# A change to a kernel

A Trainium2 kernel in raw Bass. Each change is traced through the code before it is run; then its result is given, and at the end why.

## The inputs

From the reference program:

~~~python
D_MODEL = 1024
BATCH = 1
SEQ = 256
DEPTH = 2
N_MIXERS = 2
MLA_HEADS = 8
MLA_Q_RANK = 256
MLA_KV_RANK = 256
MLA_NOPE = 128
MLA_ROPE = 64
MLA_V = 128
ROPE_THETA = 10000.0
Q_BLOCK = 128
MAX_POS_OFFSET = 2048
MLSTM_PF = 2
MLSTM_INNER = MLSTM_PF * D_MODEL
MLSTM_HEADS = 4
MLSTM_HD = MLSTM_INNER // MLSTM_HEADS
MLSTM_CONV = 4
MLSTM_QKV_BLOCK = 4
MLSTM_CHUNK = 64
N_EXPERTS = 16
N_GROUPS = 4
EXPERTS_PER_GROUP = N_EXPERTS // N_GROUPS
TOP_K = 2
EXPERT_FF = 512
DN_ALPHA = (2.0 * DEPTH) ** 0.25
DN_BETA = (8.0 * DEPTH) ** -0.25
LN_EPS = 1e-5
N_MLA_LAYERS = (DEPTH + 1) // 2
N_MLSTM_LAYERS = DEPTH // 2
kernel_name = "hybrid_mla_mlstm_grouped_moe_deepnorm"
~~~

The reference program's inputs, by name, type and shape:

~~~text
x: float32 [1, 256, 1024]
positions: int32 [1, 256]
router_w: float32 [1024, 16]
router_b: float32 [16]
mla_w_in: float32 [1, 1024, 576]
mla_g_q: float32 [1, 256]
mla_w_uq: float32 [1, 256, 1536]
mla_g_kv: float32 [1, 256]
mla_w_ukv: float32 [1, 256, 2048]
mla_w_o: float32 [1, 1024, 1024]
mlstm_w_in: float32 [1, 1024, 4096]
mlstm_conv_w: float32 [1, 4, 2048]
mlstm_conv_b: float32 [1, 2048]
mlstm_w_q: float32 [1, 512, 4, 4]
mlstm_w_k: float32 [1, 512, 4, 4]
mlstm_w_v: float32 [1, 512, 4, 4]
mlstm_w_ig: float32 [1, 6144, 4]
mlstm_b_ig: float32 [1, 4]
mlstm_w_fg: float32 [1, 6144, 4]
mlstm_b_fg: float32 [1, 4]
mlstm_g_out: float32 [1, 2048]
mlstm_skip: float32 [1, 2048]
mlstm_w_out: float32 [1, 2048, 1024]
moe_w_gate: float32 [2, 16, 1024, 512]
moe_w_up: float32 [2, 16, 1024, 512]
moe_w_down: float32 [2, 16, 512, 1024]
ln_g: float32 [2, 2, 1024]
ln_b: float32 [2, 2, 1024]
~~~

## The kernel

This version passes the check below. Parts that the changes do not touch are left out, as marked.

~~~python
from contextlib import ExitStack
import concourse.bass as bass
from concourse import mybir
F32 = mybir.dt.float32
BF16 = mybir.dt.bfloat16
I32 = mybir.dt.int32
ALU = mybir.AluOpType
ACT = mybir.ActivationFunctionType
AX = mybir.AxisListType
P = 128
D = 1024
S = 256
TC = S // P
DC = D // P
HEADS = 8
Q_RANK = KV_RANK = 256
RC = Q_RANK // P
ROPE = 64
HALF = ROPE // 2
HEADS_PER_ROPE = P // HALF
SCALE = (128 + ROPE) ** -0.5
INNER = 2048
IC = INNER // P
M_HEADS = 4
CPH = IC // M_HEADS
HD = INNER // M_HEADS
TAPS = 4
BLK = 4
EXPERTS = 16
GROUPS = 4
PER_GROUP = 4
FF = 512
FC = FF // P
PAIRS = EXPERTS // 2
SLOTS = 64
MAX_ROUNDS = S // SLOTS
ALPHA = (2.0 * 2) ** 0.25
EPS = 1e-5
DOUBLINGS = S.bit_length() - 1
FAR = 1024.0
NEG = -1e30
RING = 12
UNIT = 2048
W_IN = 0
W_UQ = W_IN + DC * 576
W_UKV = W_UQ + RC * 1536
W_O = W_UKV + RC * 2048
M_UNITS_IN = IC
M_UNITS = IC + IC // 2
TWO_PI = 6.283185307179586
PI_A = 6.28125
PI_B = 0.0019350051879882812
PI_C = TWO_PI - PI_A - PI_B
MAGIC = 1.5 * 2 ** 23
COL_GQ, COL_GKV, COL_CONVW, COL_CONVB = 0, 2, 4, 4 + TAPS * IC
COL_GOUT = COL_CONVB + IC
COL_SKIP = COL_GOUT + IC
COL_INVF = COL_SKIP + IC
COLS = COL_INVF + 1
class Steps:
    def __init__(self, engine, sem):
        self.engine, self.sem, self.n = engine, sem, 0
    def did(self, instruction):
        self.n += 1
        return instruction.then_inc(self.sem, 1)
    def settle(self):
        self.engine.wait_ge(self.sem, self.n)
def build_trunk(nc, a, out):
    with ExitStack() as ctx:
        sems = {}
        def sem(name):
            if name not in sems:
                sems[name] = ctx.enter_context(nc.semaphore(name))
            return sems[name]
        def sb(name, shape, dt=F32):
            return ctx.enter_context(nc.sbuf_tensor(name, shape, dt))
        bank = [ctx.enter_context(nc.psum_tensor(f"bank{i}", [P, 512], F32)) for i in range(8)]
        ring = sb("ring", [P, RING * UNIT])
# ... lines 79 to 82 left out
        ident = sb("ident", [P, P])
# ... lines 84 to 86 left out
        before = sb("before", [P, P])
# ... lines 88 to 91 left out
        mean_var = sb("mean_var", [P, TC, 2])
        rstd = sb("rstd", [P, TC])
        lower = sb("lower", [P, PER_GROUP, PER_GROUP])
        router_b = sb("router_b", [P, EXPERTS])
        router_w = sb("router_w", [P, DC, EXPERTS])
        gate_b = sb("gate_b", [P, 2 * M_HEADS])
        gate_w = sb("gate_w", [P, 3 * IC, 2 * M_HEADS])
        w_blocks = sb("w_blocks", [P, 3, IC, BLK])
        block_mask = sb("block_mask", [P, P // BLK])
        half_pi = sb("half_pi", [P, 1])
        eps = sb("eps", [P, 1])
        head_row = sb("head_row", [M_HEADS, M_HEADS, P])
        extra_pairs_at = sb("extra_pairs_at", [P, 4], I32)
# ... lines 105 to 107 left out
            def __init__(self):
                self.at = 0
# ... lines 110 to 121 left out
                    v = v.rearrange(f"p ({' '.join(names)}) -> p {' '.join(names)}",
                                    **dict(zip(names, shape)))
                return v
        block = ctx.enter_context(nc.Block())
        class A:
            v = Carve()
            oT = v(HEADS, S)
            ang = v(S)
            turns = v(2, S)
            posf = v(S)
            cos = v(S)
            sin = v(S)
            sq = v(2, 256)
# ... lines 135 to 147 left out
            mx = v(HEADS, 2)
            nm = v(HEADS, 2)
            sm = v(HEADS, 2)
            rc = v(HEADS, 2)
            p = v(2, 384)
            pT = v(2, 384)
            norm = qn.rearrange("p h s -> p (h s)").rearrange("p (t d) -> p t d", t=TC)
        class E:
            v = Carve()
            norm = v(TC, D)
            parts = v(3, TC, D, dt=BF16)
            rest = v(2, TC, D)
            lg = v(TC, EXPERTS)
            sc = v(TC, EXPERTS)
            sel = v(TC, EXPERTS)
            above = v(TC * GROUPS, PER_GROUP, PER_GROUP)
            tied = v(TC * GROUPS, PER_GROUP, PER_GROUP)
            rank = v(TC, EXPERTS)
            top = v(TC, EXPERTS)
# ... lines 167 to 187 left out
            hT = v(FC, 2 * SLOTS)
            ye = v(2, FF)
        class M:
            v = Carve()
            sxc = v(IC, S)
            zT = v(IC, S)
            val = v(TC, INNER)
            p = v(M_HEADS, 384)
            pre = v(TC, 2 * M_HEADS)
            fa = v(TC, M_HEADS)
            fb = v(TC, M_HEADS)
            lf = v(TC, M_HEADS)
            b = v(TC, M_HEADS)
            aa = v(TC, M_HEADS)
            mt = v(TC, M_HEADS)
# ... lines 203 to 209 left out
            w2 = v(2)
            later = v.at
            xm = v(4, S + TAPS - 1)
            cv = v(2, S)
            cv2 = v(2, S)
            xc = v(3, S)
            w3 = v(2, 3, P)
            qk = v(2, 2, S)
            vT = v(2, S)
            v.at = later
            hn = v(TC, 2 * HD)
            norm = hn
            mrow = v(2, P + S)
            ar = v(384)
            er = v(384)
# ... lines 225 to 228 left out
        LN_BANKS = (LN.mla, LN.moe, LN.mlstm, LN.moe)
        LN_STEPS = 2 * TC
        TURN_BANKS = (4, 2)
        LN_NORM = (A.norm, E.norm, M.norm, E.norm)
# ... lines 233 to 236 left out
        LANDED = ("slot{}_landed", "slot{}_landed_again")
        LANDED_BEFORE = (0, 16 * M_UNITS // RING)
        def extra_pairs(engine, layer):
            return engine.value_load(extra_pairs_at[0:1, layer:layer + 1], min_val=0,
                                     max_val=PAIRS * (MAX_ROUNDS - 1))
        def slot(u):
            return ring[:, u * UNIT:(u + 1) * UNIT]
        PROJ = [("qn", 0), ("qpe", 0), ("qn", 1), ("qpe", 1), ("qn", 2), ("kn", 0), ("qn", 3), ("kn", 1),
                ("kn", 2), ("kn", 3), ("v", 0), ("v", 1), ("v", 2), ("v", 3)]
        @block.sync
        def _(sp):
            def load(dst, src, name):
                sp.dma_start(dst, src).then_inc(sem(name), 16)
            for part in range(4):
                ks = slice(part * DC // 4, (part + 1) * DC // 4)
# ... lines 252 to 257 left out
            load(wo, a["mla_o"], "w_o_in")
            load(x_tok[:, :, :], a["x"].rearrange("(c p) d -> p c d", p=P), "x_in")
            load(ln_gb[:, :, :], a["ln"][0].partition_broadcast(P), "ln_gb_in")
            for name, dst, src in (("small", router_w[:, :, :], a["router_w"]),
                                   ("small", router_b[:, :], a["router_b"].partition_broadcast(P)),
                                   ("small", gate_b[:, :], a["gate_b"].partition_broadcast(P)),
                                   ("small", gate_w[:, :, :], a["gate_w"]),
                                   ("small", w_blocks[:, :, :, :], a["w_blocks"])):
                load(dst, src, "small_in")
            def next_ln(n):
                sp.wait_ge(sem("ln_done"), LN_STEPS * n)
                load(ln_gb[:, :, :], a["ln"][n].partition_broadcast(P), "ln_gb_in")
            def moe(layer, first_free, order=range(RING)):
                for u in order:
                    first_free(u)
                    load(slot(u), a["moe"][layer, 0, u], LANDED[layer].format(u))
                next_ln(2 * layer + 1)
                sp.wait_ge(sem(f"moe{layer}_rounds"), 1)
                extra = extra_pairs(sp, layer)
                with sp.Fori(0, extra + (PAIRS - 1)) as before_it:
                    for u in range(RING):
                        sp.wait_ge(sem(f"moe{layer}_used"), before_it * RING + (u + 1))
                        sp.dma_start(slot(u), a["moe"][layer, bass.ds((before_it + 1) % PAIRS, 1), u].rearrange("a p n -> (a p) n")
                                     ).then_inc(sem(LANDED[layer].format(u)), 16)
                return extra
            def mla_region_free(u):
                begin, end = u * UNIT, (u + 1) * UNIT
                if begin < W_UQ:
                    sp.wait_ge(sem("c_ready"), TC)
                if end > W_UQ and begin < W_O:
                    sp.wait_ge(sem("proj_made"), len(PROJ))
                if end > W_O and begin < W_O + HEADS * D:
                    sp.wait_ge(sem("y_ready"), 4)
            extra = moe(0, mla_region_free, [10, 11, *range(10)])
            def mlstm_unit_used(u):
                if u < IC // 2:
                    sp.wait_ge(sem("xm_made"), 2 * u + 2)
                elif u < IC:
                    sp.wait_ge(sem("z_made"), 2 * (u - IC // 2) + 2)
                elif u < M_UNITS - 1:
                    sp.wait_ge(sem("out_used"), u - IC + 1)
                else:
                    sp.wait_ge(sem("y_ready"), 8)
            for u in range(M_UNITS):
                if u < RING:
                    sp.wait_ge(sem("moe0_used"), extra * RING + (PAIRS - 1) * RING + u + 1)
                else:
                    mlstm_unit_used(u - RING)
# ... lines 306 to 309 left out
            for t in range(TC):
                sp.wait_ge(sem("ln_done"), 3 * LN_STEPS + 2 * t + 2)
                sp.dma_start(out.rearrange("(c p) d -> p c d", p=P)[:, t, :], x_tok[:, t, :]
                             ).then_inc(sem("stored"), 16)
            sp.wait_ge(sem("stored"), 16 * TC)
        @block.gpsimd
        def _(pool):
            own = Steps(pool, sem("pool_steps"))
            def select(dst, src, pattern, op, fill, base, mul):
                own.did(nc.gpsimd.affine_select(out=dst, in_=src, pattern=pattern, compare_op=op, fill=fill,
                                                base=base, channel_multiplier=mul))
# ... lines 321 to 342 left out
            select(block_mask[:, :], block_mask[:, :], [[BLK, P // BLK]], ALU.is_gt, 0.0, BLK, -1)
            nc.gpsimd.tensor_copy(ident_bf[:, :], ident[:, :]).then_inc(sem("consts"), 1)
            pool.wait_ge(sem("kpe_ready"), 1)
            for j in range(HEADS_PER_ROPE):
                rows = slice(j * HALF, (j + 1) * HALF)
                nc.gpsimd.tensor_copy(A.kpe_of[rows, j], A.kpe[rows]).then_inc(sem("kpe_of_ready"), 1)
            def moe(layer):
                s = f"moe{layer}_"
                for t in range(TC):
                    pool.wait_ge(sem("x_part0"), layer * TC + t + 1)
                    nc.gpsimd.tensor_tensor(E.rest[:, 0, t], x_tok[:, t], E.parts[:, 0, t], ALU.subtract
                                            ).then_inc(sem("x_rest0"), 1)
                for t in range(TC):
                    pool.wait_ge(sem("x_part1"), layer * TC + t + 1)
                    nc.gpsimd.tensor_tensor(E.rest[:, 1, t], E.rest[:, 0, t], E.parts[:, 1, t], ALU.subtract
                                            ).then_inc(sem("x_rest1"), 1)
                def gates_of(g):
                    pool.wait_ge(sem(s + "oh"), g + 1)
                    nc.gpsimd.tensor_tensor(
                        E.ohg, E.oh, E.gate_all[:, :, bass.ds(g * 2, 2)].unsqueeze(3).broadcast_to([P, TC, 2, SLOTS]),
                        ALU.mult).then_inc(sem(s + "ohg"), 1)
                gates_of(0)
                pool.wait_ge(sem(f"moe{layer}_rounds"), 1)
                extra = extra_pairs(pool, layer)
                with pool.Fori(1, extra + PAIRS) as g:
                    pool.wait_ge(sem(s + "gates_turned"), g)
                    gates_of(g)
            moe(0)
            pool.wait_ge(sem("ln_done"), 2 * LN_STEPS)
            pool.wait_ge(sem("small_in"), 16 * 5)
            for c in range(IC):
                if c >= 2:
                    pool.wait_ge(sem("qkv_made"), c - 1)
                made = nc.gpsimd.tensor_tensor(
                    M.w3[:, c % 2].rearrange("p w (g j) -> p w g j", j=BLK),
                    block_mask[:, :].unsqueeze(1).unsqueeze(3).broadcast_to([P, 3, P // BLK, BLK]),
                    w_blocks[:, :, c].unsqueeze(2).broadcast_to([P, 3, P // BLK, BLK]), ALU.mult)
                made.then_inc(sem("w3_made"), 1)
            for h in range(M_HEADS):
                cs = slice(h * CPH, (h + 1) * CPH)
                pool.wait_ge(sem("hT_taken"), (h + 1) * CPH)
                nc.gpsimd.tensor_tensor(M.zT[:, cs], M.sxc[:, cs], M.zT[:, cs], ALU.mult).then_inc(sem("u_ready"), 1)
            moe(1)
        @block.scalar
        def _(act):
            own = Steps(act, sem("act_steps"))
            def rstd_root(n, t):
                act.wait_ge(sem("ln_var"), n * TC + t + 1)
                nc.scalar.activation(rstd[:, t:t + 1], mean_var[:, t, 1:2], ACT.Sqrt, bias=eps[:, :]
                                     ).then_inc(sem("ln_root"), 1)
            def turned_x(n):
                for t in range(TC):
                    for j in range(2):
                        act.wait_ge(sem("xT_made"), LN_STEPS * n + 2 * t + j + 1)
                        nc.scalar.copy(xT[:, j * 4:j * 4 + 4, t * P:(t + 1) * P],
                                       bank[TURN_BANKS[t] + j][:, :].rearrange("p (k s) -> p k s", k=4)
                                       ).then_inc(sem("xT_ready"), 1)
# ... lines 400 to 403 left out
            own.settle()
            nc.scalar.activation(A.cos, A.cos, ACT.Sin, scale=-1.0, bias=half_pi[:, :]).then_inc(sem("rope_ready"), 1)
            for t in range(TC):
                act.wait_ge(sem("c_ready"), t + 1)
# ... lines 408 to 415 left out
            for k in range(RC):
                nc.scalar.activation(A.ckvT[:, k], bank[5][:, k * S:(k + 1) * S], ACT.Identity,
                                     scale=cols[:, COL_GKV + k:COL_GKV + k + 1]).then_inc(sem("ckvT_ready"), 1)
            def project_out(i, dst, src):
                act.wait_ge(sem("proj_made"), i + 1)
                nc.scalar.copy(dst, src).then_inc(sem("proj_by_act"), 1)
            for i, (what, j) in enumerate(PROJ):
                if i % 2 == 0:
# ... lines 424 to 444 left out
            def moe(layer):
                s = f"moe{layer}_"
                ln = 2 * layer + 1
                turned_x(2 * layer)
                for t in range(TC):
                    act.wait_ge(sem("ln_done"), 2 * layer * LN_STEPS + 2 * t + 2)
                    nc.scalar.copy(E.parts[:, 0, t], x_tok[:, t]).then_inc(sem("x_part0"), 1)
                for t in range(TC):
                    act.wait_ge(sem("x_rest0"), layer * TC + t + 1)
                    nc.scalar.copy(E.parts[:, 1, t], E.rest[:, 0, t]).then_inc(sem("x_part1"), 1)
                act.wait_ge(sem("logits"), layer + 1)
                nc.scalar.activation(E.sc, bank[6][:, 0:TC * EXPERTS].rearrange("p (t e) -> p t e", t=TC), ACT.Sigmoid
                                     ).then_inc(sem("scores"), 1)
                for t in range(TC):
                    act.wait_ge(sem("x_rest1"), layer * TC + t + 1)
                    nc.scalar.copy(E.parts[:, 2, t], E.rest[:, 1, t]).then_inc(sem("x_part2"), 1)
                def gathered(count):
                    act.wait_ge(sem(s + "gathered"), count)
                    nc.scalar.copy(E.xg[:, 4:8], bank[7][:, :].rearrange("p (k s) -> p k s", k=4)
                                   ).then_inc(sem(s + "xg_by_act"), 1)
                gathered(1)
                act.wait_ge(sem(f"moe{layer}_rounds"), 1)
                extra = extra_pairs(act, layer)
                with act.Fori(0, extra + PAIRS) as g:
                    act.wait_ge(sem(s + "used"), g * RING + DC)
                    nc.scalar.activation(E.sg, bank[4][:, :], ACT.Silu).then_inc(sem(s + "silu"), 1)
                    gathered(g + 2)
                    act.wait_ge(sem(s + "h_turned"), g + 1)
                    nc.scalar.copy(E.hT, bank[4][:, :].rearrange("p (k s) -> p k s", k=FC)
                                   ).then_inc(sem(s + "hT"), 1)
                    act.wait_ge(sem(s + "used"), g * RING + RING)
                    nc.scalar.copy(E.ye[:, 1], bank[4][:, :]).then_inc(sem(s + "ye1"), 1)
                for t in range(TC):
                    rstd_root(ln, t)
            moe(0)
            turned_x(1)
            for c in range(IC + 2):
                if c < IC:
                    act.wait_ge(sem("xm_made"), c + 1)
                    if c >= 4:
                        act.wait_ge(sem("conv_done"), c - 3)
                        act.wait_ge(sem("qkv_made"), c - 3)
                    if c == 0:
                        act.wait_ge(sem("pads"), 1)
                    nc.scalar.copy(M.xm[:, c % 4, TAPS - 1:], bank[c % 2][:, 0:S]).then_inc(sem("xm_ready"), 1)
                    act.wait_ge(sem("conv_done"), c + 1)
                    if c >= 3:
                        act.wait_ge(sem("qkv_made"), c - 2)
                    nc.scalar.activation(M.xc[:, c % 3], M.cv[:, c % 2], ACT.Silu).then_inc(sem("xc_ready"), 1)
                    act.wait_ge(sem("xc_ready"), c + 1)
                    own.did(nc.scalar.activation(M.sxc[:, c], M.xc[:, c % 3], ACT.Copy,
                                                 scale=cols[:, COL_SKIP + c:COL_SKIP + c + 1]))
                if c >= 2:
                    d = c - 2
                    act.wait_ge(sem("qkv_made"), d + 1)
                    if d >= 2:
                        act.wait_ge(sem("scored"), d - 1)
                    nc.scalar.copy(M.val[:, :, d * P:(d + 1) * P],
                                   bank[4 + d % 2][:, 0:S].rearrange("p (t n) -> p t n", t=TC)
                                   ).then_inc(sem("v_ready"), 1)
                    nc.scalar.copy(M.vT[:, d % 2], bank[4 + d % 2][:, S:2 * S]).then_inc(sem("v_ready"), 1)
            def z_silu(c):
                act.wait_ge(sem("z_made"), c + 1)
                nc.scalar.activation(M.zT[:, c], bank[c % 2][:, 0:S], ACT.Silu).then_inc(sem("z_ready"), 1)
            z_silu(0)
            z_silu(1)
            act.wait_ge(sem("pre_ready"), 1)
# ... lines 512 to 514 left out
            own.settle()
            nc.scalar.activation(M.fa, M.fb, ACT.Ln, bias=1.0).then_inc(sem("log_ready"), 1)
            for c in range(2, 8):
                z_silu(c)
            act.wait_ge(sem("m_ready"), 1)
            nc.scalar.activation(M.em, M.mt, ACT.Exp, scale=-1.0).then_inc(sem("em_ready"), 1)
            for h in range(M_HEADS):
                act.wait_ge(sem("reach_ready"), h + 1)
                nc.scalar.activation(M.er, M.ar, ACT.Exp, scale=-1.0).then_inc(sem("decay_ready"), 1)
                z_silu(8 + h)
            for h in range(M_HEADS):
                if h < 2:
                    z_silu(12 + 2 * h)
                    z_silu(13 + 2 * h)
                act.wait_ge(sem("h_var"), h + 1)
                nc.scalar.activation(M.w1, M.w2, ACT.Sqrt, bias=eps[:, :]).then_inc(sem("h_root"), 1)
            for t in range(TC):
                rstd_root(2, t)
            moe(1)
        @block.vector
        def _(dve):
            own = Steps(dve, sem("dve_steps"))
            V = nc.vector
            def layer_norm(n, t, y_made):
# ... lines 539 to 562 left out
                for hs in halves:
                    V.scalar_tensor_tensor(out=x[:, hs], in0=r[:, hs], scalar=rstd[:, t:t + 1], in1=ln_gb[:, 1, hs],
                                           op0=ALU.mult, op1=ALU.add).then_inc(sem("ln_done"), 1)
            dve.wait_ge(sem("pos_in"), 16)
            dve.wait_ge(sem("cols_in"), 16)
# ... lines 568 to 597 left out
            def rotate(src):
                ab = src.rearrange("p (b s) -> p b s", b=2)
                own.did(V.tensor_tensor(A.rt[:, 0], ab, A.cos.unsqueeze(1).broadcast_to([P, 2, S]), ALU.mult))
                return V.tensor_tensor(A.rt[:, 1], ab, A.sin.unsqueeze(1).broadcast_to([P, 2, S]), ALU.mult)
            def rotated(dst):
                own.did(V.tensor_tensor(dst[:, 0], A.rt[:, 0, 0], A.rt[:, 1, 1], ALU.subtract))
                return V.tensor_tensor(dst[:, 1], A.rt[:, 0, 1], A.rt[:, 1, 0], ALU.add)
# ... lines 605 to 649 left out
            def moe(layer):
# ... lines 651 to 653 left out
                    dve.wait_ge(sem("small_in"), 16 * 5)
# ... lines 655 to 680 left out
                def by_group(v):
                    return v.rearrange("p t (g j) -> p (t g) j", j=PER_GROUP)
# ... lines 683 to 705 left out
                def one_hot(g):
                    V.tensor_tensor(
                        E.oh, slot_no[:, :].unsqueeze(1).unsqueeze(1).broadcast_to([P, TC, 2, SLOTS]),
                        E.posm_all[:, :, bass.ds(g * 2, 2)].unsqueeze(3).broadcast_to([P, TC, 2, SLOTS]),
                        ALU.is_equal).then_inc(sem(s + "oh"), 1)
                def gathered(count):
                    dve.wait_ge(sem(s + "gathered"), count)
                    V.tensor_copy(E.xg[:, 0:4], bank[6][:, :].rearrange("p (k s) -> p k s", k=4)
                                  ).then_inc(sem(s + "xg_by_dve"), 1)
# ... lines 715 to 733 left out
                with dve.Fori(0, extra + PAIRS) as g:
# ... lines 735 to 740 left out
                    gathered(g + 2)
                    dve.wait_ge(sem(s + "used"), g * RING + DC + 2)
                    V.tensor_copy(E.ye[:, 0], bank[5][:, :]).then_inc(sem(s + "ye0"), 1)
                for t in range(TC):
                    layer_norm(ln, t, lambda t, half: dve.wait_ge(sem(s + "added"), extra * (2 * TC) + PAIRS * 2 * TC))
            moe(0)
            V.memset(M.xm[:, :, 0:TAPS - 1], 0.0).then_inc(sem("pads"), 1)
            for c in range(IC + 2):
                if c < IC:
# ... lines 750 to 767 left out
                if c >= 2:
                    d = c - 2
                    dve.wait_ge(sem("qkv_made"), d + 1)
                    if d >= 2:
                        dve.wait_ge(sem("scored"), d - 1)
                    V.tensor_copy(M.qk[:, d % 2], bank[2 + d % 2][:, :].rearrange("p (a s) -> p a s", a=2)
                                  ).then_inc(sem("qk_ready"), 1)
                if c >= 3 and (c - 3) % CPH == CPH - 1 or c == IC + 1:
                    h = (c - 3) // CPH if c <= IC else M_HEADS - 1
                    dve.wait_ge(sem("scored"), (h + 1) * CPH)
                    V.tensor_scalar(M.p[:, h], bank[6][:, 0:384], HD ** -0.5, None, ALU.mult
                                    ).then_inc(sem("s_taken"), 1)
            own.did(V.tensor_tensor(M.pre, bank[7][:, 0:16].rearrange("p (t n) -> p t n", t=TC),
                                    gate_b[:, :].unsqueeze(1).broadcast_to([P, TC, 2 * M_HEADS]), ALU.add))
            own.settle()
            V.tensor_scalar(M.lf, M.pre[:, :, M_HEADS:], 0.0, None, ALU.min).then_inc(sem("pre_ready"), 1)
            dve.wait_ge(sem("log_ready"), 1)
            V.tensor_tensor(M.lf, M.lf, M.fa, ALU.subtract).then_inc(sem("lf_ready"), 1)
            dve.wait_ge(sem("b_made"), 1)
            b_psum = bank[2][:, 0:TC * M_HEADS].rearrange("p (t n) -> p t n", t=TC)
            own.did(V.tensor_copy(M.b, b_psum))
            V.tensor_tensor(M.aa, M.pre[:, :, 0:M_HEADS], b_psum, ALU.subtract).then_inc(sem("a_ready"), 1)
            own.did(V.memset(M.mrow[0:M_HEADS, :, 0:P], 0.0))
            dve.wait_ge(sem("a_turned"), 1)
# ... lines 792 to 833 left out
                V.tensor_tensor(M.w2, M.w2, M.rd, ALU.mult).then_inc(sem("h_var"), 1)
                dve.wait_ge(sem("h_root"), h + 1)
# ... lines 836 to 840 left out
                    dve.wait_ge(sem("hn_turned"), 2 * (h - 1))
# ... lines 842 to 845 left out
                    dve.wait_ge(sem("hn_turned"), 2 * h + j + 1)
# ... lines 847 to 851 left out
                            in1=M.sxc[:, c], op0=ALU.mult, op1=ALU.add).then_inc(sem("hT_taken"), 1)
# ... lines 853 to 856 left out
        def _(pe):
# ... lines 858 to 900 left out
            pe.wait_ge(sem("kpe_of_ready"), HEADS_PER_ROPE)
# ... lines 902 to 944 left out
            def turn_x(n):
                for t in range(TC):
                    for k in range(DC):
                        if k % 4 == 0:
                            pe.wait_ge(sem("ln_done"), n * LN_STEPS + 2 * t + k // 4 + 1)
                        last = nc.tensor.transpose(bank[TURN_BANKS[t] + k // 4][:, (k % 4) * P:(k % 4) * P + P],
                                                   x_tok[:, t, k * P:(k + 1) * P], ident[:, :])
                        if k % 4 == 3:
                            last.then_inc(sem("xT_made"), 1)
            def moe(layer):
# ... lines 955 to 957 left out
                    pe.wait_ge(sem("small_in"), 16 * 5)
# ... lines 959 to 974 left out
                def gather():
                    for k in range(DC):
                        for i in range(3 * TC):
                            part, t = divmod(i, TC)
                            last = mm(bank[6 + k // 4][:, (k % 4) * P:(k % 4) * P + P],
                                      E.parts[:, part, t, k * P:(k + 1) * P],
                                      E.oh[:, t].rearrange("p a s -> p (a s)"), start=(i == 0), stop=(i == 3 * TC - 1))
                    last.then_inc(sem(s + "gathered"), 1)
# ... lines 983 to 988 left out
                with pe.Fori(0, extra + PAIRS) as g:
# ... lines 990 to 1024 left out
                    for half in range(2):
                        pe.wait_ge(sem(s + f"ye{half}"), g + 1)
                        for t in range(TC):
                            mm(bank[LN.moe[t][half]][:, :], E.gt_sb[:, t], E.ye[:, half], start=False, stop=False,
                               skip_group_check=True).then_inc(sem(s + "added"), 1)
            moe(0)
            turn_x(1)
            pe.wait_ge(sem("xT_ready"), 2 * 2 * TC)
            def unit_landed(u):
                pe.wait_ge(sem(LANDED[1].format(u % RING)), 16 * (u // RING + 1))
            def inner(c, out_bank, name):
                if c % 2 == 0:
                    unit_landed(c // 2)
                w = slot(c // 2 % RING).rearrange("p (c k n) -> p c k n", c=2, k=DC)
                for k in range(DC):
                    last = mm(out_bank[:, 0:S], w[:, c % 2, k], xT[:, k], start=(k == 0), stop=(k == DC - 1))
                last.then_inc(sem(name), 1)
            for i in range(IC + 3):
# ... lines 1043 to 1046 left out
                if 2 <= i <= IC + 1:
                    c = i - 2
                    pe.wait_ge(sem("w3_made"), c + 1)
                    pe.wait_ge(sem("xc_ready"), c + 1)
                    if c >= 2:
                        pe.wait_ge(sem("qk_ready"), c - 1)
                        pe.wait_ge(sem("v_ready"), 2 * (c - 1))
                    w3, xc, xm = M.w3[:, c % 2], M.xc[:, c % 3], M.xm[:, c % 4, TAPS - 1:]
                    mm(bank[2 + c % 2][:, 0:S], w3[:, 0], xc, start=True, stop=True)
                    mm(bank[2 + c % 2][:, S:], w3[:, 1], xc, start=True, stop=True)
                    for t in range(TC):
                        mm(bank[4 + c % 2][:, t * P:(t + 1) * P], xm[:, t * P:(t + 1) * P], w3[:, 2],
                           start=True, stop=True)
                    mm(bank[4 + c % 2][:, S:], w3[:, 2], xm, start=True, stop=True).then_inc(sem("qkv_made"), 1)
                if i >= 3:
                    c = i - 3
                    pe.wait_ge(sem("qk_ready"), c + 1)
                    pe.wait_ge(sem("v_ready"), 2 * (c + 1))
                    q, k, v = M.qk[:, c % 2, 0], M.qk[:, c % 2, 1], M.vT[:, c % 2]
                    h, first = divmod(c, CPH)
                    if h and first == 0:
                        pe.wait_ge(sem("s_taken"), h)
                    mm(bank[6][:, 0:S], k[:, 0:P], q, start=(first == 0), stop=False, skip_group_check=True)
                    mm(bank[6][:, S:S + P], k[:, P:S], q[:, P:S], start=False, stop=False, skip_group_check=True)
                    for part, src in enumerate((q, k, v)):
                        for t in range(TC):
                            last = mm(bank[7][:, t * 8:t * 8 + 8], src[:, t * P:(t + 1) * P],
                                      gate_w[:, part * IC + c], start=(c == part == t == 0), stop=False,
                                      skip_group_check=True)
                    last.then_inc(sem("scored"), 1)
            def z(c):
                if c < 2:
                    pe.wait_ge(sem("xm_ready"), IC)
                else:
                    pe.wait_ge(sem("z_ready"), c - 1)
                inner(IC + c, bank[c % 2], "z_made")
            for c in range(4):
# ... lines 1084 to 1086 left out
            mm(bank[2][:, 4:8], upto[:, :], M.lf[:, 1], start=True, stop=False)
            mm(bank[2][:, 4:8], ones[:, :], M.lf[:, 0], start=False, stop=True).then_inc(sem("b_made"), 1)
            z(4)
            pe.wait_ge(sem("a_ready"), 1)
# ... lines 1091 to 1105 left out
            def head(h):
                pe.wait_ge(sem("w_ready"), max(2, h + 1))
                if h:
                    pe.wait_ge(sem("hn_ready"), TC * h)
                else:
                    pe.wait_ge(sem("em_ready"), 1)
                vs = slice(h * HD, (h + 1) * HD)
                w = M.p[:, h]
                products = ((0, w[:, 0:P], 0, True, True), (1, w[:, P:S], 0, True, False),
                            (1, w[:, S:S + P], 1, False, True))
                for t, lhs, key, start, stop in products:
                    mm(bank[4][:, 2 * h + t:2 * h + t + 1], lhs, ones[:, 0:1], start=start, stop=stop)
                for t, lhs, key, start, stop in products:
                    last = mm(bank[2 + t][:, :], lhs, M.val[:, key, vs], start=start, stop=stop)
                last.then_inc(sem("num_made"), 1)
            def turn(h):
                pe.wait_ge(sem("hn_ready"), TC * (h + 1))
                if h == 0:
                    pe.wait_ge(sem("reach_ready"), M_HEADS)
                for j in range(2):
                    if h or j:
                        pe.wait_ge(sem("hT_taken"), 2 * (2 * h + j))
                    for cc in range(2):
                        ch = (h % 2) * HD + (2 * j + cc) * P
                        for t in range(TC):
                            last = nc.tensor.transpose(bank[5][:, cc * S + t * P:cc * S + t * P + P],
                                                       M.hn[:, t, ch:ch + P], ident[:, :])
                    last.then_inc(sem("hn_turned"), 1)
            def way_out(h):
                pe.wait_ge(sem("u_ready"), h + 1)
                if h == 0:
                    pe.wait_ge(sem("z_ready"), IC)
                    pe.wait_ge(sem("s_taken"), M_HEADS)
                for j in range(CPH // 2):
                    unit_landed(IC + h * CPH // 2 + j)
                for t in range(TC):
                    for half in range(2):
                        for c in range(h * CPH, (h + 1) * CPH):
                            u = IC + c // 2
                            w = slot(u % RING).rearrange("p (c n) -> p c n", c=2)
                            last = mm(bank[LN.mlstm[t][half]][:, :], M.zT[:, c, t * P:(t + 1) * P],
                                      w[:, c % 2, half * 512:half * 512 + 512], start=(c == 0), stop=(c == IC - 1),
                                      skip_group_check=True)
                            if (t, half) == (TC - 1, 1) and c % 2 and c < IC - 1:
                                last.then_inc(sem("out_used"), 1)
                        if h == M_HEADS - 1:
                            last.then_inc(sem("y_ready"), 1)
            head(0)
            z(12)
            z(13)
            turn(0)
            z(14)
            z(15)
            for h in range(M_HEADS):
                if h:
                    turn(h)
                if h + 1 < M_HEADS:
                    head(h + 1)
                if h:
                    way_out(h - 1)
            way_out(M_HEADS - 1)
            moe(1)
def build(nc, shapes):
    a = {name: nc.dram_tensor(f"in_{name}", shape, dt, kind="ExternalInput").ap()
         for name, (shape, dt) in shapes.items()}
    out = nc.dram_tensor("out", (S, D), F32, kind="ExternalOutput").ap()
    build_trunk(nc, a, out)
def kernel(**inputs):
# ... lines 1174 to 1176 left out
    def get(name):
        return np.asarray(inputs[name])
    def columns(v):
        return v.reshape(-1, P).T
# ... lines 1181 to 1193 left out
    arrays["cols"] = np.concatenate([
# ... lines 1195 to 1197 left out
        np.tile(inv_freq, P // HALF)[:, None]], 1)
    arrays["ln"] = np.stack([get("ln_g"), get("ln_b")], 2).reshape(4, 2, D)
    arrays["router_w"] = get("router_w").reshape(DC, P, EXPERTS).transpose(1, 0, 2)
    arrays["router_b"] = get("router_b")
    arrays["gate_b"] = np.concatenate([get("mlstm_b_ig")[0], get("mlstm_b_fg")[0]])
    arrays["gate_w"] = np.concatenate([get("mlstm_w_ig")[0], get("mlstm_w_fg")[0]], -1
                                      ).reshape(3 * IC, P, 2 * M_HEADS).transpose(1, 0, 2)
    arrays["w_blocks"] = np.stack([get(f"mlstm_w_{n}")[0].reshape(IC, P, BLK).transpose(1, 0, 2) for n in "qkv"], 1)
    up = np.stack([get("moe_w_gate"), get("moe_w_up")]).reshape(2, 2, PAIRS, 2, DC, P, FF)
    up = up.transpose(1, 2, 4, 5, 0, 3, 6).reshape(2, PAIRS, DC, P, UNIT)
    down = get("moe_w_down").reshape(2, PAIRS, 2, 2, 2, P, 2, 512)
    down = down.transpose(0, 1, 6, 3, 5, 4, 2, 7).reshape(2, PAIRS, 4, P, UNIT)
    arrays["moe"] = np.concatenate([up, down], 2)
# ... lines 1211 to 1219 left out
~~~

## The check

Each version is built for the chip and then run in the instruction-level simulator with its race detector on. The run must end, and the outputs must be finite and agree with the reference within bounds. A version can fail by a data race, a semaphore race, a deadlock, NaN or inf, wrong values, a read of memory that it has not written, or a refusal by the build. The simulator fills memory that was never written with NaN and refuses most reads of bytes that still belong to an earlier tile. The race detector takes semaphore waits and drains, with what follows from them, as order. Queue order serves between TensorE's matmuls and transposes, except in the row-tile case below; on another engine it does not order a compute instruction's write after an earlier compute instruction's read, whatever the distance. It also counts as data races, when nothing orders them, two engines on one PSUM bank and 32-partition quadrant, reads included; two matmuls from different row tiles of one tiling mode into one bank and quadrant; and two Pool instructions in which different Q7 cores both read or both write the same 16 partitions, the cores being counted from each operand's start partition. A wait on an engine's compute instruction covers its earlier compute instructions. Most reads of SBUF or PSUM bytes last written under another tensor's name are refused, padding included.

## Change 1, to the kernel above

~~~diff
--- before.py
+++ after.py
@@ -51,6 +51,7 @@
 PI_A = 6.28125
 PI_B = 0.0019350051879882812
 PI_C = TWO_PI - PI_A - PI_B
+V_COLS = P + 2 * M_HEADS
 MAGIC = 1.5 * 2 ** 23
 COL_GQ, COL_GKV, COL_CONVW, COL_CONVB = 0, 2, 4, 4 + TAPS * IC
 COL_GOUT = COL_CONVB + IC
@@ -95,7 +96,8 @@
         router_b = sb("router_b", [P, EXPERTS])
         router_w = sb("router_w", [P, DC, EXPERTS])
         gate_b = sb("gate_b", [P, 2 * M_HEADS])
-        gate_w = sb("gate_w", [P, 3 * IC, 2 * M_HEADS])
+        gate_qk = sb("gate_qk", [P, IC, 2 * M_HEADS])
+        gate_v = sb("gate_v", [P, IC, 2 * M_HEADS])
         w_blocks = sb("w_blocks", [P, 3, IC, BLK])
         block_mask = sb("block_mask", [P, P // BLK])
         half_pi = sb("half_pi", [P, 1])
@@ -125,7 +127,6 @@
         block = ctx.enter_context(nc.Block())
         class A:
             v = Carve()
-            oT = v(HEADS, S)
             ang = v(S)
             turns = v(2, S)
             posf = v(S)
@@ -151,12 +152,15 @@
             rc = v(HEADS, 2)
             p = v(2, 384)
             pT = v(2, 384)
+            oT = v(HEADS, S)
+            gate_w = ring[:, (RING - 1) * UNIT:(RING - 1) * UNIT + 3 * IC * BLK * 2 * M_HEADS].rearrange(
+                "p (w c j n) -> p w c j n", w=3, c=IC, j=BLK)
             norm = qn.rearrange("p h s -> p (h s)").rearrange("p (t d) -> p t d", t=TC)
         class E:
             v = Carve()
-            norm = v(TC, D)
             parts = v(3, TC, D, dt=BF16)
             rest = v(2, TC, D)
+            norm = v(TC, D)
             lg = v(TC, EXPERTS)
             sc = v(TC, EXPERTS)
             sel = v(TC, EXPERTS)
@@ -191,8 +195,9 @@
             v = Carve()
             sxc = v(IC, S)
             zT = v(IC, S)
-            val = v(TC, INNER)
+            val = v(TC, IC, V_COLS)
             p = v(M_HEADS, 384)
+            gv = v(TC, 2 * M_HEADS)
             pre = v(TC, 2 * M_HEADS)
             fa = v(TC, M_HEADS)
             fb = v(TC, M_HEADS)
@@ -213,9 +218,8 @@
             cv = v(2, S)
             cv2 = v(2, S)
             xc = v(3, S)
-            w3 = v(2, 3, P)
+            w3 = v(2, 2 * P + V_COLS)
             qk = v(2, 2, S)
-            vT = v(2, S)
             v.at = later
             hn = v(TC, 2 * HD)
             norm = hn
@@ -261,7 +265,7 @@
             for name, dst, src in (("small", router_w[:, :, :], a["router_w"]),
                                    ("small", router_b[:, :], a["router_b"].partition_broadcast(P)),
                                    ("small", gate_b[:, :], a["gate_b"].partition_broadcast(P)),
-                                   ("small", gate_w[:, :, :], a["gate_w"]),
+                                   ("small", A.gate_w, a["gate_w"]),
                                    ("small", w_blocks[:, :, :, :], a["w_blocks"])):
                 load(dst, src, "small_in")
             def next_ln(n):
@@ -288,6 +292,8 @@
                     sp.wait_ge(sem("proj_made"), len(PROJ))
                 if end > W_O and begin < W_O + HEADS * D:
                     sp.wait_ge(sem("y_ready"), 4)
+                if u == RING - 1:
+                    sp.wait_ge(sem("gate_w_made"), 1)
             extra = moe(0, mla_region_free, [10, 11, *range(10)])
             def mlstm_unit_used(u):
                 if u < IC // 2:
@@ -346,6 +352,21 @@
             for j in range(HEADS_PER_ROPE):
                 rows = slice(j * HALF, (j + 1) * HALF)
                 nc.gpsimd.tensor_copy(A.kpe_of[rows, j], A.kpe[rows]).then_inc(sem("kpe_of_ready"), 1)
+            pool.wait_ge(sem("small_in"), 16 * 5)
+            pool.wait_ge(sem("kpe_of_ready"), HEADS_PER_ROPE)
+            own.did(nc.gpsimd.tensor_tensor(A.gate_w, A.gate_w, w_blocks[:, :, :, :].unsqueeze(4).broadcast_to(
+                [P, 3, IC, BLK, 2 * M_HEADS]), ALU.mult))
+            own.settle()
+            def add(dst, x, y):
+                own.did(nc.gpsimd.tensor_tensor(dst, x, y, ALU.add))
+            add(A.gate_w[:, :, :, 0], A.gate_w[:, :, :, 0], A.gate_w[:, :, :, 1])
+            add(A.gate_w[:, :, :, 2], A.gate_w[:, :, :, 2], A.gate_w[:, :, :, 3])
+            own.settle()
+            add(A.gate_w[:, 0:2, :, 0], A.gate_w[:, 0:2, :, 0], A.gate_w[:, 0:2, :, 2])
+            add(gate_v[:, :, :], A.gate_w[:, 2, :, 0], A.gate_w[:, 2, :, 2])
+            own.settle()
+            nc.gpsimd.tensor_tensor(gate_qk[:, :, :], A.gate_w[:, 0, :, 0], A.gate_w[:, 1, :, 0], ALU.add
+                                    ).then_inc(sem("gate_w_made"), 1)
             def moe(layer):
                 s = f"moe{layer}_"
                 for t in range(TC):
@@ -369,18 +390,20 @@
                     gates_of(g)
             moe(0)
             pool.wait_ge(sem("ln_done"), 2 * LN_STEPS)
-            pool.wait_ge(sem("small_in"), 16 * 5)
             for c in range(IC):
                 if c >= 2:
                     pool.wait_ge(sem("qkv_made"), c - 1)
+                own.did(nc.gpsimd.tensor_copy(M.w3[:, c % 2, 3 * P:], gate_v[:, c]))
                 made = nc.gpsimd.tensor_tensor(
-                    M.w3[:, c % 2].rearrange("p w (g j) -> p w g j", j=BLK),
+                    M.w3[:, c % 2, 0:3 * P].rearrange("p (w g j) -> p w g j", w=3, j=BLK),
                     block_mask[:, :].unsqueeze(1).unsqueeze(3).broadcast_to([P, 3, P // BLK, BLK]),
                     w_blocks[:, :, c].unsqueeze(2).broadcast_to([P, 3, P // BLK, BLK]), ALU.mult)
                 made.then_inc(sem("w3_made"), 1)
-            for h in range(M_HEADS):
-                cs = slice(h * CPH, (h + 1) * CPH)
-                pool.wait_ge(sem("hT_taken"), (h + 1) * CPH)
+                own.settle()
+            for i in range(IC // 2):
+                cs = slice(2 * i, 2 * i + 2)
+                pool.wait_ge(sem("hT_taken"), 2 * i + 2)
+                pool.wait_ge(sem("z_ready"), 2 * i + 2)
                 nc.gpsimd.tensor_tensor(M.zT[:, cs], M.sxc[:, cs], M.zT[:, cs], ALU.mult).then_inc(sem("u_ready"), 1)
             moe(1)
         @block.scalar
@@ -497,12 +520,9 @@
                 if c >= 2:
                     d = c - 2
                     act.wait_ge(sem("qkv_made"), d + 1)
-                    if d >= 2:
-                        act.wait_ge(sem("scored"), d - 1)
-                    nc.scalar.copy(M.val[:, :, d * P:(d + 1) * P],
-                                   bank[4 + d % 2][:, 0:S].rearrange("p (t n) -> p t n", t=TC)
+                    nc.scalar.copy(M.val[:, :, d],
+                                   bank[4 + d % 2][:, 0:TC * V_COLS].rearrange("p (t n) -> p t n", t=TC)
                                    ).then_inc(sem("v_ready"), 1)
-                    nc.scalar.copy(M.vT[:, d % 2], bank[4 + d % 2][:, S:2 * S]).then_inc(sem("v_ready"), 1)
             def z_silu(c):
                 act.wait_ge(sem("z_made"), c + 1)
                 nc.scalar.activation(M.zT[:, c], bank[c % 2][:, 0:S], ACT.Silu).then_inc(sem("z_ready"), 1)
@@ -523,11 +543,11 @@
                 nc.scalar.activation(M.er, M.ar, ACT.Exp, scale=-1.0).then_inc(sem("decay_ready"), 1)
                 z_silu(8 + h)
             for h in range(M_HEADS):
+                act.wait_ge(sem("h_var"), h + 1)
+                nc.scalar.activation(M.w1, M.w2, ACT.Sqrt, bias=eps[:, :]).then_inc(sem("h_root"), 1)
                 if h < 2:
                     z_silu(12 + 2 * h)
                     z_silu(13 + 2 * h)
-                act.wait_ge(sem("h_var"), h + 1)
-                nc.scalar.activation(M.w1, M.w2, ACT.Sqrt, bias=eps[:, :]).then_inc(sem("h_root"), 1)
             for t in range(TC):
                 rstd_root(2, t)
             moe(1)
@@ -777,8 +797,12 @@
                     dve.wait_ge(sem("scored"), (h + 1) * CPH)
                     V.tensor_scalar(M.p[:, h], bank[6][:, 0:384], HD ** -0.5, None, ALU.mult
                                     ).then_inc(sem("s_taken"), 1)
-            own.did(V.tensor_tensor(M.pre, bank[7][:, 0:16].rearrange("p (t n) -> p t n", t=TC),
-                                    gate_b[:, :].unsqueeze(1).broadcast_to([P, TC, 2 * M_HEADS]), ALU.add))
+            dve.wait_ge(sem("v_ready"), IC)
+            own.did(V.tensor_reduce(M.gv, M.val[:, :, :, P:].rearrange("p t c n -> p t n c"), AX.X, ALU.add))
+            own.settle()
+            own.did(V.tensor_tensor(M.gv, M.gv, bank[7][:, 0:16].rearrange("p (t n) -> p t n", t=TC), ALU.add))
+            own.settle()
+            own.did(V.tensor_tensor(M.pre, M.gv, gate_b[:, :].unsqueeze(1).broadcast_to([P, TC, 2 * M_HEADS]), ALU.add))
             own.settle()
             V.tensor_scalar(M.lf, M.pre[:, :, M_HEADS:], 0.0, None, ALU.min).then_inc(sem("pre_ready"), 1)
             dve.wait_ge(sem("log_ready"), 1)
@@ -1050,30 +1074,29 @@
                     pe.wait_ge(sem("xc_ready"), c + 1)
                     if c >= 2:
                         pe.wait_ge(sem("qk_ready"), c - 1)
-                        pe.wait_ge(sem("v_ready"), 2 * (c - 1))
+                        pe.wait_ge(sem("v_ready"), c - 1)
+                    if c == 0:
+                        pe.wait_ge(sem("gate_w_made"), 1)
                     w3, xc, xm = M.w3[:, c % 2], M.xc[:, c % 3], M.xm[:, c % 4, TAPS - 1:]
-                    mm(bank[2 + c % 2][:, 0:S], w3[:, 0], xc, start=True, stop=True)
-                    mm(bank[2 + c % 2][:, S:], w3[:, 1], xc, start=True, stop=True)
+                    mm(bank[2 + c % 2][:, 0:S], w3[:, 0:P], xc, start=True, stop=True)
+                    mm(bank[2 + c % 2][:, S:], w3[:, P:2 * P], xc, start=True, stop=True)
                     for t in range(TC):
-                        mm(bank[4 + c % 2][:, t * P:(t + 1) * P], xm[:, t * P:(t + 1) * P], w3[:, 2],
-                           start=True, stop=True)
-                    mm(bank[4 + c % 2][:, S:], w3[:, 2], xm, start=True, stop=True).then_inc(sem("qkv_made"), 1)
+                        mm(bank[7][:, t * 8:t * 8 + 8], xc[:, t * P:(t + 1) * P], gate_qk[:, c],
+                           start=(c == t == 0), stop=False, skip_group_check=True)
+                    for t in range(TC):
+                        last = mm(bank[4 + c % 2][:, t * V_COLS:(t + 1) * V_COLS], xm[:, t * P:(t + 1) * P],
+                                  w3[:, 2 * P:], start=True, stop=True)
+                    last.then_inc(sem("qkv_made"), 1)
                 if i >= 3:
                     c = i - 3
                     pe.wait_ge(sem("qk_ready"), c + 1)
-                    pe.wait_ge(sem("v_ready"), 2 * (c + 1))
-                    q, k, v = M.qk[:, c % 2, 0], M.qk[:, c % 2, 1], M.vT[:, c % 2]
+                    q, k = M.qk[:, c % 2, 0], M.qk[:, c % 2, 1]
                     h, first = divmod(c, CPH)
                     if h and first == 0:
                         pe.wait_ge(sem("s_taken"), h)
                     mm(bank[6][:, 0:S], k[:, 0:P], q, start=(first == 0), stop=False, skip_group_check=True)
-                    mm(bank[6][:, S:S + P], k[:, P:S], q[:, P:S], start=False, stop=False, skip_group_check=True)
-                    for part, src in enumerate((q, k, v)):
-                        for t in range(TC):
-                            last = mm(bank[7][:, t * 8:t * 8 + 8], src[:, t * P:(t + 1) * P],
-                                      gate_w[:, part * IC + c], start=(c == part == t == 0), stop=False,
-                                      skip_group_check=True)
-                    last.then_inc(sem("scored"), 1)
+                    mm(bank[6][:, S:S + P], k[:, P:S], q[:, P:S], start=False, stop=False, skip_group_check=True
+                       ).then_inc(sem("scored"), 1)
             def z(c):
                 if c < 2:
                     pe.wait_ge(sem("xm_ready"), IC)
@@ -1109,30 +1132,29 @@
                     pe.wait_ge(sem("hn_ready"), TC * h)
                 else:
                     pe.wait_ge(sem("em_ready"), 1)
-                vs = slice(h * HD, (h + 1) * HD)
+                if h == 0:
+                    pe.wait_ge(sem("v_ready"), IC)
                 w = M.p[:, h]
                 products = ((0, w[:, 0:P], 0, True, True), (1, w[:, P:S], 0, True, False),
                             (1, w[:, S:S + P], 1, False, True))
                 for t, lhs, key, start, stop in products:
                     mm(bank[4][:, 2 * h + t:2 * h + t + 1], lhs, ones[:, 0:1], start=start, stop=stop)
                 for t, lhs, key, start, stop in products:
-                    last = mm(bank[2 + t][:, :], lhs, M.val[:, key, vs], start=start, stop=stop)
+                    last = mm(bank[2 + t][:, :], lhs, M.val[:, key, h * CPH:(h + 1) * CPH, 0:P], start=start, stop=stop)
                 last.then_inc(sem("num_made"), 1)
-            def turn(h):
+            def turn(h, j):
                 pe.wait_ge(sem("hn_ready"), TC * (h + 1))
-                if h == 0:
+                if h == j == 0:
                     pe.wait_ge(sem("reach_ready"), M_HEADS)
-                for j in range(2):
-                    if h or j:
-                        pe.wait_ge(sem("hT_taken"), 2 * (2 * h + j))
-                    for cc in range(2):
-                        ch = (h % 2) * HD + (2 * j + cc) * P
-                        for t in range(TC):
-                            last = nc.tensor.transpose(bank[5][:, cc * S + t * P:cc * S + t * P + P],
-                                                       M.hn[:, t, ch:ch + P], ident[:, :])
-                    last.then_inc(sem("hn_turned"), 1)
+                else:
+                    pe.wait_ge(sem("hT_taken"), 2 * (2 * h + j))
+                for cc in range(2):
+                    ch = (h % 2) * HD + (2 * j + cc) * P
+                    for t in range(TC):
+                        last = nc.tensor.transpose(bank[5][:, cc * S + t * P:cc * S + t * P + P],
+                                                   M.hn[:, t, ch:ch + P], ident[:, :])
+                last.then_inc(sem("hn_turned"), 1)
             def way_out(h):
-                pe.wait_ge(sem("u_ready"), h + 1)
                 if h == 0:
                     pe.wait_ge(sem("z_ready"), IC)
                     pe.wait_ge(sem("s_taken"), M_HEADS)
@@ -1141,6 +1163,8 @@
                 for t in range(TC):
                     for half in range(2):
                         for c in range(h * CPH, (h + 1) * CPH):
+                            if t == half == 0 and c % 2 == 0:
+                                pe.wait_ge(sem("u_ready"), c // 2 + 1)
                             u = IC + c // 2
                             w = slot(u % RING).rearrange("p (c n) -> p c n", c=2)
                             last = mm(bank[LN.mlstm[t][half]][:, :], M.zT[:, c, t * P:(t + 1) * P],
@@ -1153,17 +1177,23 @@
             head(0)
             z(12)
             z(13)
-            turn(0)
+            turn(0, 0)
+            head(1)
+            turn(0, 1)
             z(14)
             z(15)
-            for h in range(M_HEADS):
-                if h:
-                    turn(h)
-                if h + 1 < M_HEADS:
-                    head(h + 1)
-                if h:
-                    way_out(h - 1)
-            way_out(M_HEADS - 1)
+            turn(1, 0)
+            head(2)
+            turn(1, 1)
+            way_out(0)
+            turn(2, 0)
+            head(3)
+            turn(2, 1)
+            way_out(1)
+            turn(3, 0)
+            turn(3, 1)
+            way_out(2)
+            way_out(3)
             moe(1)
 def build(nc, shapes):
     a = {name: nc.dram_tensor(f"in_{name}", shape, dt, kind="ExternalInput").ap()
@@ -1201,7 +1231,8 @@
     arrays["router_b"] = get("router_b")
     arrays["gate_b"] = np.concatenate([get("mlstm_b_ig")[0], get("mlstm_b_fg")[0]])
     arrays["gate_w"] = np.concatenate([get("mlstm_w_ig")[0], get("mlstm_w_fg")[0]], -1
-                                      ).reshape(3 * IC, P, 2 * M_HEADS).transpose(1, 0, 2)
+                                        ).reshape(3, IC, P // BLK, BLK, 2 * M_HEADS
+                                                  ).transpose(2, 0, 1, 3, 4).repeat(BLK, 0)
     arrays["w_blocks"] = np.stack([get(f"mlstm_w_{n}")[0].reshape(IC, P, BLK).transpose(1, 0, 2) for n in "qkv"], 1)
     up = np.stack([get("moe_w_gate"), get("moe_w_up")]).reshape(2, 2, PAIRS, 2, DC, P, FF)
     up = up.transpose(1, 2, 4, 5, 0, 3, 6).reshape(2, PAIRS, DC, P, UNIT)
~~~

### Trace

1. Hunks in order.
 - `V_COLS = P + 2 * M_HEADS` = 136.
 - SBUF `gate_w` (384 floats) becomes `gate_qk` and `gate_v` (128 each).
 - `A.oT` moves to the end of A; `A.gate_w` is a view of ring unit 11.
 - `E.norm` moves behind `E.parts` and `E.rest`.
 - M: `val` is (2,16,136), `gv` is new, `w3` is (2,392), `vT` is gone.
 - SP: gate_w loads into the ring; unit 11 waits `gate_w_made`.
 - Pool: folds gate weights with `w_blocks`; copies `gate_v` into `w3`; `u_ready` goes from 4 to 8 steps.
 - ACT: one `v_ready` per chunk instead of two; `h_root` now precedes `z_silu(12)` to `z_silu(15)`.
 - DVE: reduces the gate columns of `val`.
 - PE: gate matmuls move into the qkv step (bank 7); v is 136 wide in banks 4 and 5; `head` and `turn(h, j)` are reordered.
 - Host: `gate_w` becomes [128,3,16,4,8].

2. Ring unit 11. `A.gate_w` starts at 11*2048 = 22528 and holds 3*16*4*8 = 1536 floats, within 2048. `W_UQ` = 4608, `W_UKV` = 7680, `W_O` = 11776, and the MLA weights end at 19968, so nothing shares the unit. Both writers and readers use the name `ring`. Pool waits `small_in` 80, the full count of five loads. SP overwrites the unit only after `gate_w_made` 1, which sits on the last Pool read. Can SP stall for ever there? Pool needs only `kpe_ready` and `small_in` first, neither behind MoE loads, so it cannot.

3. Fold arithmetic. `w3[p, g, j]` is mask times `w_blocks[p, c, j]`, so output channel 4g+j receives x[p]*w[p,j] for p in group g. The gate contribution per row p is the sum over j of w[p,j]*Gw[4(p//4)+j, n]. The host reshape to (3,16,32,4,8), transpose and `.repeat(BLK, 0)` gives row p the group p//4. The adds make 0+1 and 2+3, then 0+2 for q and k, and `gate_v` takes 0+2 of v. `gate_qk` adds q and k, both applied to `xc`; v uses `xm`. The values agree with the former sums up to fp32 rounding.

4. Order inside Pool. Each stage is followed by `own.settle()` before dependent reads; the two adds within a stage touch disjoint bytes. All operands start at partition 0, so the same core serves the same partitions. The `kpe_of` copies start at other partitions, and Pool now waits `kpe_of_ready` 4 before going on; the Trainium skill warns that consecutive Pool instructions are no barrier between cores, and waits stand here.

5. Operand shapes. The first multiply has views [P,3,16,4,8], four free dims. The Trainium skill names the Vector engine's tensor-tensor layout as three 3-D patterns. Is this refused? `A.gate_w` is contiguous (one run of 1536), and `w_blocks` unsqueezed is 192 at step 1 with an inner 0-step of 8, so all three collapse to [192, 8]. Whether the builder collapses them is not shown, so this stays a residual risk. The first two adds have [P,3,16,8], three free dims. The reduce input is [P,2,8,16], reduced on the last dim into `gv` [P,2,8].

6. Moving operand in `head`: `M.val[:, key, h * CPH:(h + 1) * CPH, 0:P]` is [P,4,128] against a [P,512] bank. 512 elements each, order c then n, as before. A shape-strict matmul would object; the printed lines do not decide. Bank width for v: 2*136 = 272 of 512.

7. Bank 7. First write is now at i = 2, c = 0, t = 0 with `start=True`; it clears the bank's bits, so columns 8 to 15 at t = 1 overwrite, then later chunks add. The earlier reader is ACT's `gathered` copy in `moe(0)`. PE has waited `xc_ready` 1, a later ACT instruction, so that read is covered. DVE reads bank 7 after `scored` 16, which PE issues at i = 18, after the last gate matmul at i = 17.

8. v path. For c, PE waits `v_ready` c-1: at c = 2 one copy, chunk 0 out of bank 4; at c = 15 fourteen, chunk 13 out of bank 5. ACT waits `qkv_made` d+1. The removed `scored` wait protected only `vT`; `val` chunks are written once. `xm` and `xc` reuse is held by `qkv_made`, on the last matmul reading them. PE dropped the per-chunk wait for v, but DVE waits `v_ready` 16 before `pre`, so the PE work behind `a_ready` follows it, and `head(0)` waits 16 itself before banks 4 and 5 are reused by heads and turns.

9. `w3`. Pool waits `qkv_made` c-1 before both writes. `w3_made` is on the later instruction, which covers the earlier copy. `gate_v` was settled long before. `M.w3` aliasing `A.oT` is held by `ln_done` 8.

10. Arena. A's other members and E's `parts` and `rest` both move down 2048, so their mutual overlap stays. `oT` now ends A, away from `parts` and `rest` (0..7168) if A runs past about 9200 floats; lines 135 to 147 are left out, though 2048 for `qn` and the heads' keys, values and scores suggest so. For layer 1, `parts[:, 0, 0]` lies in `sxc`, whose Pool reads precede `u_ready`. `rest[:, 0, 0]` is 3072..4096, still `sxc`; `rest[:, 0, 1]` starts at 4096 in `zT`, but waits for `x_part0` of t = 1, hence `ln_done` of both halves, hence all of `way_out`. That is safe.
 `E.norm` at 7168 is written after `added`, and M's `zT` and `val` come after `ln_done`.
 M's early tail is 1036+512+512+768+784+1024 = 4636 against 5132 before, while what precedes it grows 272; the arena size is not printed, but that peak falls.

11. Cycle check at the heads. PE: `head(0)`, `z(12)` needs `z_ready` 11, `z(13)` needs 12; ACT gave 12 through `z_silu(8 + h)`. ACT then waits `h_var` 1, from DVE after `num_made` 1. It gives `h_root` 1, then silu 12 and 13. `turn(0, 0)` needs `hn_ready` 2; `head(1)` the same; `turn(0, 1)` needs `hT_taken` 2, from `hn_turned` 1. `z(14)` needs `z_ready` 13. ACT's second `h_var` comes from `head(1)`, issued before `z(14)`. So no cycle there.
 `head(2)` stands between `turn(1, 0)` and `turn(1, 1)` and needs `w_ready` 3 and `hn_ready` 4. Would DVE make the third `w` only after `turn(1, 1)`? Lines 792 to 833 are left out; ACT finishes all four `decay_ready` before `h_root` 1, so the decays precede `head(2)`. Nothing printed closes a cycle.

12. Overwrites from the new order. `head(1)` writes banks 2 to 4 after `hn_ready` 2, when DVE's reads for head 0 are behind it. `turn(1, 0)` waits `hT_taken` 4, freeing bank 5; `turn(3, 1)` waits 14. DVE's wait on `hn_turned` 2(h-1) still holds the two `hn` halves.

13. `u_ready`. Pool step i waits `hT_taken` 2i+2 and `z_ready` 2i+2; at i = 7 both are 16. PE waits c//2+1 at t = half = 0, even c: 1 first, 8 at c = 14. `way_out(0)` needs `u_ready` 2, given by `hT_taken` 4 and `z_ready` 4. Later t and half passes read the same chunks, already waited for.

14. Weighing. No certain fault found. Remaining risks, first met first: a build refusal of the four-free-dim multiply, or of the three-dim moving operand; then a cycle through the unprinted `w_ready` lines. The riskiest new access is the earlier bank 7 accumulation; `pe.wait_ge(sem("xc_ready"), c + 1)` closes it against ACT's last gather read. The forecast is that the version passes.

Verdict before the run: it passes the check (chance of passing: 75 in 100).

### Result

The version passed the check.

## Why change 1 passed

A near version failed with a data race:

~~~text
RaceCondition: Serialization hazard (Pool instruction with Q7 core 0 reading SBUF partitions 32-47 then Pool instruction with Q7 core 2 reading SBUF partitions 32-47): the earlier instruction is Pool instruction #28 and engine Pool is only synchronized with Pool instructions through #26 when the current instruction issues; two Q7 cores both reading, or both writing, the same 16 SBUF partitions at the same time can corrupt data and hang the Pool engine (seen on trn2 hardware). Make the Pool engine wait for the earlier instruction's completion before it issues the current one.
Earlier instruction:
[cut]
~~~

From that version to this one:

~~~diff
--- before.py
+++ after.py
@@ -354,4 +354,5 @@
                 nc.gpsimd.tensor_copy(A.kpe_of[rows, j], A.kpe[rows]).then_inc(sem("kpe_of_ready"), 1)
             pool.wait_ge(sem("small_in"), 16 * 5)
+            pool.wait_ge(sem("kpe_of_ready"), HEADS_PER_ROPE)
             own.did(nc.gpsimd.tensor_tensor(A.gate_w, A.gate_w, w_blocks[:, :, :, :].unsqueeze(4).broadcast_to(
                 [P, 3, IC, BLK, 2 * M_HEADS]), ALU.mult))
~~~

The risky place is the boundary in the Pool stream between the four `kpe_of` copies and the new gate multiply. The copies use `rows = slice(j * HALF, (j + 1) * HALF)`, so they start at 0, 32, 64 and 96. Cores are counted from the operand's start partition, so in the copy starting at 32 core 0 reads partitions 32-47. The multiply's operands start at 0, so there core 2 reads 32-47. The message states the rule: two cores both reading or both writing the same 16 partitions must be separated by a wait for the earlier instruction's completion.

In the near version only `pool.wait_ge(sem("small_in"), 16 * 5)` stood between them, and that orders loads, not Pool work. The message's pair fits: #28 is likely the copy with j = 1, and the later instruction likely the multiply. The sole differing line, `pool.wait_ge(sem("kpe_of_ready"), HEADS_PER_ROPE)`, waits for 4 increments, one from each copy.

Before the change, no such multiply followed the copies. Pool's next work was `moe(0)`, behind `x_part0`, which likely followed PE's own `pe.wait_ge(sem("kpe_of_ready"), HEADS_PER_ROPE)` through the layer's results.

On a chip. No chip run of this version is shown, and a pass in the simulator leaves that open.

The trace in hindsight. Step 4 decided it: it found the `kpe_of_ready` wait between copies and multiply and gave the reason, though step 14 named bank 7 as the riskiest access instead. One wording in step 4 is too wide: "The `kpe_of` copies start at other partitions"; the copy with j = 0 starts at 0, and only the three at 32, 64 and 96 map cores differently from the multiply. The result settles the build doubts of steps 5 and 6 (the multiply's views, the four-by-128 moving operand) and the cycle doubt of step 11. Step 10's place for `oT` and step 11's `w_ready` order rested on left-out lines.

To carry over. When Pool work is added after Pool instructions whose operands start at another partition, recount which core touches each 16 partitions and look for a wait, direct or through other engines, or an explicit drain that covers the earlier instructions' completion; a wait on a load whose issuer had not waited for them does not give it.
